# A change to a kernel

A Trainium2 kernel in raw Bass. Each change is traced through the code before it is run; then its result is given, and at the end why.

## The inputs

From the reference program:

~~~python
D_MODEL = 1024
BATCH = 1
SEQ = 1024
DEPTH = 2
DEC_BATCH = 8
DEC_SEQ = 1
PAST_LEN = 2048
PAGE_SIZE = 128
N_A = (DEPTH + 1) // 2
N_B = DEPTH - N_A
A_HEADS = 4
A_INNER = D_MODEL
A_HDIM = A_INNER // A_HEADS
CONV_W = 4
A_CHUNK = 128
B_GROUPS = ((128, 1), (512, 4), (2048, 16))
N_GROUPS = len(B_GROUPS)
B_HEADS = 4
B_HDIM = D_MODEL // 8
B_WIDTH = B_HEADS * B_HDIM
B_BLOCK = 128
N_MEM = 256
M_HEADS = 4
M_HDIM = D_MODEL // 8
M_WIDTH = M_HEADS * M_HDIM
ROPE_THETA = 10000.0
EPS = 1e-6
A_IN = 3 * A_INNER + 2 * M_WIDTH
B_IN = N_GROUPS * B_WIDTH + B_WIDTH + 2 * M_WIDTH
KV_B = N_GROUPS * 2 * B_WIDTH
kernel_name = 'yoco_mlstm_dilated_attn_step'
~~~

The reference program's inputs, by name, type and shape:

~~~text
x_prompt: float32 [1, 1024, 1024]
x_sample: float32 [8, 1, 1024]
mem_prompt: float32 [1, 256, 1024]
state_conv: float32 [1, 8, 3, 1024]
state_C: float32 [1, 8, 4, 256, 256]
state_n: float32 [1, 8, 4, 256]
state_m: float32 [1, 8, 4]
cache_win0: float32 [8, 128, 2, 4, 128]
cache_win1: float32 [8, 512, 2, 4, 128]
cache_win2: float32 [8, 2048, 2, 4, 128]
cache_mem_kv: float32 [2, 8, 256, 2, 4, 128]
g_pre: float32 [2, 1024]
g_post: float32 [2, 1024]
w_in_a: float32 [1, 1024, 4096]
conv_w_a: float32 [1, 4, 1024]
conv_b_a: float32 [1, 1024]
w_q_a: float32 [1, 4, 256, 256]
w_k_a: float32 [1, 4, 256, 256]
w_v_a: float32 [1, 4, 256, 256]
w_if_a: float32 [1, 3072, 8]
b_if_a: float32 [1, 8]
g_hn_a: float32 [1, 1024]
skip_a: float32 [1, 1024]
w_out_a: float32 [1, 1536, 1024]
g_kv: float32 [1024]
w_kv_b: float32 [1024, 3072]
w_in_b: float32 [1, 1024, 3072]
w_out_b: float32 [1, 1024, 1024]
w_mkv: float32 [2, 1024, 1024]
~~~

## The kernel

This version passes the check below. Parts that the changes do not touch are left out, as marked.

~~~python
import itertools
from contextlib import ExitStack
import concourse.bass as bass
from concourse import mybir
F32 = mybir.dt.float32
BF16 = mybir.dt.bfloat16
ALU = mybir.AluOpType
ACT = mybir.ActivationFunctionType
AX = mybir.AxisListType
P = 128
T = 1024
NS = 8
W = T + NS
SEG = W // 3
D = 1024
KT = D // P
H = 4
HP = H * NS
CH = 128
NCH = T // CH
NMEM = 256
# ... lines 22 to 24 left out
NEG = -1e30
# ... lines 26 to 31 left out
        self.sem, self.n = sem, 0
    def up(self, by=1):
        self.n += by
        return self.sem
def build(nc, a, o):
    with ExitStack() as ctx:
# ... lines 38 to 40 left out
        def sig(name):
            if name not in signals:
                signals[name] = Signal(ctx.enter_context(nc.semaphore(name)))
            return signals[name]
        HT = sb("HT", [P, KT * W])
        BIG = sb("BIG", [P, 24 * W])
        WT = 1040
        WK = sb("WK", [P, 8 * WT])
        SLOT = 1536
        NSLOT = 3
        RING = sb("RING", [P, NSLOT * SLOT])
        TRIG = sb("TRIG", [P, 2 * W])
        CST = sb("CST", [P, C_END])
        VEC = sb("VEC", [P, KT, NROW])
        XTRA = sb("XTRA", [P, NCH * 3 * CH])
# ... lines 56 to 96 left out
        COEF = SM[:, 132:132 + 96].rearrange("p (i k) -> p i k", k=3)
# ... lines 98 to 160 left out
        for x, first in (("zg", 3), ("qm", 4), ("zm", 5)):
# ... lines 162 to 164 left out
        ITEM = {it["name"]: n for n, it in enumerate(items)}
# ... lines 166 to 189 left out
        def released(n):
            kind, v = items[n]["release"]
# ... lines 192 to 196 left out
        def load_item(sp, name):
# ... lines 198 to 201 left out
            at = (n % NSLOT) * SLOT
# ... lines 203 to 211 left out
        def ring(name):
            at = (ITEM[name] % NSLOT) * SLOT
# ... lines 214 to 320 left out
        def stage0_act(act):
# ... lines 322 to 325 left out
            def memory_out(l):
                act.wait_ge(sig("memkv_steps").sem, KT * (l + 1))
                for nt in range(2):
                    at = 22 * W if l == 0 else 0
# ... lines 330 to 431 left out
        def stage1_act(act):
# ... lines 433 to 465 left out
            tiles = BIG[:, :].rearrange("p (h i w) -> p i h w", h=H, i=6)
# ... lines 467 to 570 left out
        DD = WK[:, 6184:6440].rearrange("p (b n) -> p b n", b=2)
# ... lines 572 to 575 left out
        DEN = SM[:, 392:396].rearrange("p (b x) -> p b x", b=2)
        NU = NCH * H
        def qk_view(h, x, c):
            at = (h * 6 + 2 * x) * W
# ... lines 580 to 659 left out
        def stage2_act(act):
# ... lines 661 to 663 left out
            for n in range(NU + 2):
# ... lines 665 to 678 left out
                if n < NU:
# ... lines 680 to 686 left out
                    nc.scalar.activation(KW[:, b, :], PS[:, 2 + b, 0:256], ACT.Copy,
                                         scale=DD[:, b, P - 1:P]).then_inc(sig("kw_ready").up(), 1)
                if 1 <= n <= NU:
# ... lines 690 to 693 left out
                    nc.scalar.activation(HN[:, u % 2, :], PS[:, 4 + u % 2, 0:256], ACT.Copy,
                                         scale=DEN[:, u % 2, 1:2]).then_inc(sig("hn_ready").up(), 1)
# ... lines 696 to 841 left out
        def pair_load(sp, i):
            h, b, buf = i // NS, i % NS, i % 3
# ... lines 844 to 849 left out
        def pair_store(sp, i):
            h, b, buf = i // NS, i % NS, i % 3
# ... lines 852 to 854 left out
        def pair_pool(pool, i):
            buf = i % 3
# ... lines 857 to 864 left out
        def pair_act(act, i):
            act.wait_ge(sig("prod_done").sem, i + 1)
            nc.scalar.activation(CTP[:, i % 3, :], CTP[:, i % 3, :], ACT.Copy,
                                 scale=COEF[:, i, 2:3]).then_inc(sig("c_decayed").up(), 1)
        def pair_dve(dve, i):
            h, b, buf = i // NS, i % NS, i % 3
# ... lines 871 to 897 left out
                    .then_inc(sig("out_weights_loaded").sem, 16)
# ... lines 899 to 967 left out
        def stage3_dve(dve):
# ... lines 969 to 997 left out
            for h in range(H):
# ... lines 999 to 1021 left out
                gate = TRIG[:, 0:2 * W] if h == 0 else BIG[:, (h * 6 + 2) * W:(h * 6 + 4) * W]
# ... lines 1023 to 1025 left out
                                        ALU.add).then_inc(sig("values_summed").up(), 1)
            center(3)
# ... lines 1028 to 1034 stand in the diff
            at = 0
            for what, size in (("scores", nt * HP), ("cols", 4), ("row", nt * P + nt), ("turned", 2 * nt * HP),
                               ("diag", nt * HP), ("qk", nt * HP)):
                m[what] = misc[:, at:at + size]
                at += size
            SMP[name] = dict(nt=nt, base=base, values=None, key=key, value=value, query=query, tiles=tiles, queries=queries,
                             prods=prods, m=m, free=free, new=new, bank=bank, scale=scale, by_tile=by_tile)
        def unit_of(c, n):
            return (n % NS, n // NS) if c["by_tile"] else (n // c["nt"], n % c["nt"])
        def small_product(name, part):
            c = SMP[name]
            if c["bank"] is None:
                n = f"{part}{name}"
# ... lines 1048 to 1055 stand in the diff
            return SMP[name]["values"][value_buffer(name, b)]
        def value_loaded(name, b):
            return tile_loaded[value_buffer(name, b)].sem, LOADS[name, "value", b]
        def count_loads():
            n = [0] * 4
# ... lines 1061 to 1074 stand in the diff
                    buf = query_buffer(name, k)
                    if loads_query(name, k):
# ... lines 1077 to 1100 stand in the diff
        def values_used(name, b):
            return sig("values_used").sem, 7 * SMP[name]["order"] + b + 1
        def value_load(sp, name, b):
            c = SMP[name]
            depth = len(c["values"])
            if b >= depth:
                sp.wait_ge(*values_used(name, b - depth))
            else:
                sp.wait_ge(*products_before(name, c["nt"] * NS))
                if name == "A" and b == depth - 1:
                    sp.wait_ge(sig("key_sums").sem, c["base"] + c["nt"] * NS)
            s = tile_loaded[value_buffer(name, b)].sem
            for t in range(c["nt"]):
# ... lines 1114 to 1120 stand in the diff
                pool.wait_ge(*key_loaded(name, n))
# ... lines 1122 to 1128 stand in the diff
            sc = c["m"]["scores"].rearrange("p (t h b) -> p t h b", t=c["nt"], h=H)
            for n in units:
                b, t = unit_of(c, n)
                u = c["base"] + n
                dve.wait_ge(sig("key_products").sem, u + 1)
                nc.vector.tensor_reduce(
                    sc[:, t, :, b:b + 1], c["prods"][n % len(c["prods"])].rearrange("p (h d) -> p h d", h=H), AX.X, ALU.add).then_inc(sig("key_sums").up(), 1)
        def samples_new_dve(dve, name):
            c = SMP[name]
# ... lines 1138 to 1143 left out
        def samples_dve(dve, name):
            c = SMP[name]
            m, nt = c["m"], c["nt"]
# ... lines 1147 to 1152 left out
            nc.vector.tensor_scalar(cols[:, 0:1], cols[:, 0:1], c["scale"], None, ALU.mult).then_inc(sig("sample_max").up(), 1)
            dve.wait_ge(sig("sample_exp").sem, c["order"] + 1)
# ... lines 1155 to 1164 left out
        def sample_out_dve(dve, name, finish):
            dve.wait_ge(sig("sample_out_done").sem, SMP[name]["order"] + 1)
            finish(PS[:, 7, 0:HP])
        def samples_act(act, name):
            c = SMP[name]
            m, nt = c["m"], c["nt"]
# ... lines 1171 to 1178 left out
        def samples_turned_act(act, name):
            c = SMP[name]
            m, nt = c["m"], c["nt"]
# ... lines 1182 to 1184 left out
            nc.scalar.activation(m["turned"][:, 0:n], PS[:, s, 0:n], ACT.Copy).then_inc(read.up(), 1)
        def samples_pe(pe, name):
            c = SMP[name]
            m, nt = c["m"], c["nt"]
# ... lines 1189 to 1191 left out
            pe.wait_ge(sig("key_sums").sem, c["base"] + nt * NS)
# ... lines 1193 to 1200 left out
        def samples_turned_pe(pe, name):
            c = SMP[name]
            m, nt = c["m"], c["nt"]
# ... lines 1204 to 1206 left out
            pe.wait_ge(sig("sample_probs").sem, c["order"] + 1)
            for t in range(nt):
                last = nc.tensor.transpose(PS[:, s, t * HP:(t + 1) * HP], m["row"][0:HP, t * P:(t + 1) * P],
                                           ident[0:HP, 0:HP])
            if c["new"]:
                last = nc.tensor.matmul(PS[:, s, nt * HP:2 * nt * HP], ones[0:HP, :], m["diag"][0:HP, :],
                                        start=True, stop=True)
            last.then_inc(ready.up(), 1)
        def sample_values_dve(dve, name, b):
            c = SMP[name]
            nt = c["nt"]
            v = value_tiles(name, b)
            if b == 0:
# ... lines 1220 to 1234 stand in the diff
            for h in range(H):
                last = nc.tensor.matmul(PS[:, 7, h * NS + b:h * NS + b + 1], v[0][:, h * P:(h + 1) * P],
# ... lines 1237 to 1249 left out
        MEM_A, MEM_B = -1, 3
# ... lines 1251 to 1262 left out
        MEM = {MEM_A: Memory(XTRA[:, 0:2048], XTRA[:, 2048:3072], 2, 3, 6),
               MEM_B: Memory(TRIG[:, 0:2048], WK[:, 7168:8192], 16, 4, 1)}
        def memory_samples(name, l, base, order, tiles, queries, prods, q_row, free, bank=None, misc=TRIG[:, 0:1024]):
            kv = a["cache_mem_kv"][l].rearrange("b (t p) x h d -> b t p x (h d)", p=P)
            samples(name, 2, base, key=lambda b, t: kv[b, t, :, 0, :], value=lambda b, t: kv[b, t, :, 1, :],
                    query=lambda b, t: qs_d[q_row].rearrange("(h b) d -> b h d", b=NS)[b],
                    tiles=tiles, queries=queries, prods=prods, misc=misc, free=free, bank=bank)
            SMP[name].update(order=order)
# ... lines 1271 to 1282 left out
                    cols4(z_tile, stride_z, T, W), ALU.mult).then_inc(sig("sample_out_read").up(), 1)
# ... lines 1284 to 1287 left out
        def count(name, n):
            return sig(name).sem, n
        def unit(g, s):
            return 16 * (g + 1) + s
        def scaled_steps(g, s):
            return s if g == MEM_A else 16 + s
        def memory_keys_pe(pe, g):
            pe.wait_ge(sig("memory_loaded").sem, 16 if g == MEM_A else 32)
            for h in range(H):
                for t in range(2):
                    at = (h % 2) * NMEM + t * P
# ... lines 1299 to 1332 left out
        def step_pe(pe, g, s):
            u = unit(g, s)
            if s < 16:
                i, pair = s // 2, s % 2
# ... lines 1337 to 1340 left out
                    pe.wait_ge(sig("rotated").sem, 8 * g + 6 + 2 * s)
# ... lines 1342 to 1346 left out
                bank = PS[:, 3 + u % 2, :]
# ... lines 1348 to 1370 left out
            if s >= 2:
                w, i, pair = u - 2, (s - 2) // 2, s % 2
# ... lines 1373 to 1378 left out
                    pe.wait_ge(sig("yd_blocks").sem, 8)
                    pe.wait_ge(sig("sample_out_read").sem, 2)
# ... lines 1381 to 1391 left out
                last.then_inc(sig("out_ready").up(), 1)
                yield
        def step_act(act, g, s):
            u = unit(g, s)
            if s < 16:
                nk = nk_of(g, s // 2)
                act.wait_ge(*count("max_ready", u + 1))
                if s >= 2:
                    act.wait_ge(*count("probs_turned", u - 1))
# ... lines 1401 to 1411 left out
            if 1 <= s <= 16:
                w, nk = u - 1, nk_of(g, (s - 1) // 2)
                act.wait_ge(*count("probs_turned", w + 1))
                if s >= 3:
                    act.wait_ge(*count("out_ready", w - 1))
                nc.scalar.activation(PROB_T[:, w % 2, 0:2 * nk], PS[:, 5, 0:2 * nk],
                                     ACT.Copy).then_inc(sig("turned_copied").up(), 1)
        def step_dve(dve, g, s):
            u = unit(g, s)
            if s < 16:
# ... lines 1422 to 1429 stand in the diff
                dve.wait_ge(*count("probs_ready", u + 1))
                inv = INV[:, 2 * s:2 * s + 2]
# ... lines 1432 to 1437 left out
            if s >= 2:
                w, i, pair = u - 2, (s - 2) // 2, s % 2
                ps = PS[:, 6 + w % 2, 0:2 * P]
                dve.wait_ge(*count("out_ready", w + 1))
                if g in MEM:
                    m = MEM[g]
# ... lines 1444 to 1449 stand in the diff
            return [s for s in range(18) if 1 + 2 * s // 3 == x]
        def sample_memory_out(q_tile, z_tile, stride_q, stride_z, reader):
            def finish(ps):
                nc.vector.tensor_tensor(
                    cols4(q_tile, stride_q, T, W), ps.rearrange("p (h b) -> p h b", h=H),
                    cols4(z_tile, stride_z, T, W), ALU.mult).then_inc(sig("sample_out_read").up(), 1)
# ... lines 1456 to 1501 left out
        def stage4_act(act):
# ... lines 1503 to 1511 left out
            for x in range(SEG0 + 1):
                for s in steps_a(x):
                    step_act(act, MEM_A, s)
                if x < SEG0:
                    act.wait_ge(sig("projections_done").sem, x + 1)
                    at = x % 3 * SEG
# ... lines 1518 to 1527 left out
            act.dma_start(OUT["A"].post, a["g_post"][0].partition_broadcast(P)).then_inc(sig("late_weights_loaded").sem, 16)
# ... lines 1529 to 1563 left out
        OUT = {
# ... lines 1565 to 1600 left out
        def block_products(pe, x, i, kts, after=lambda kt: None):
# ... lines 1602 to 1635 left out
        def columns_at(x, n):
            return KT * "AB".index(x) + n + 1
        def columns_turn(pe, x, n, blocks):
            pe.wait_ge(sig("columns_copied").sem, columns_at(x, n))
            for i in blocks:
                lo = (BLOCKS[i] - 6) * P
                rows = rows_of(BLOCKS[i])
                last = nc.tensor.transpose(PS[0:rows, BANKS[i] + n // 4, (n % 4) * P:(n % 4 + 1) * P],
# ... lines 1644 to 1650 stand in the diff
            slots = VALUE_SLOTS[x]
            def value(i):
# ... lines 1653 to 1656 left out
            def turns(at):
                def after(kt):
                    for i in at.get(kt, ()):
# ... lines 1660 to 1687 left out
            pe.wait_ge(sig("sample_out_read").sem, order + 1)
# ... lines 1689 to 1771 left out
        def block_dve(dve, x, i):
# ... lines 1773 to 1781 left out
            for half in range(2):
                at = slice(half * 512, (half + 1) * 512)
# ... lines 1784 to 1790 left out
        def block_norm_dve(dve, x, i):
            c, n = OUT[x], rows_of(BLOCKS[i])
# ... lines 1793 to 1797 left out
                    .then_inc(sig("block_normed").up(), 1)
        def block_all_dve(dve, x, i):
# ... lines 1800 to 1806 stand in the diff
            for b in range(first, second):
                sample_values_dve(dve, x, b)
            block_all_dve(dve, x, 1)
            for b in range(second, NS):
# ... lines 1811 to 1836 left out
        def out_sp(sp, x):
            for i in range(NB):
# ... lines 1839 to 1841 left out
                if x == "A" and i == 2:
                    sp.wait_ge(sig("sample_out_read").sem, 1)
# ... lines 1844 to 1848 left out
        def stage5_pe(pe):
            def free0(pe):
                pe.wait_ge(sig("projections_copied").sem, SEG0)
            def free1(pe):
                pe.wait_ge(*count("out_read", unit(MEM_A, 16)))
            out_pe(pe, "A", free0, free1, (sig("out_weights_loaded").sem, 128), (sig("late_weights_loaded").sem, 80))
# ... lines 1855 to 1862 left out
            scale_pair(pool, 1)
        def stage5_dve(dve):
# ... lines 1865 to 1870 stand in the diff
        SQB = XTRA[:, 1536:1632].rearrange("p (g n) -> p g n", g=3)
        ROWS_QK, ROWS_V = XTRA[0:HP, 640:896], SM[0:HP, 0:P]
# ... lines 1873 to 1884 left out
        RAW, TURN = 16, 18
# ... lines 1886 to 1889 left out
        NPROD = len(ORDER)
        NUNIT = 2 * len(PAIRS)
        SLOTS = NPROD * NUNIT
# ... lines 1893 to 1981 left out
        def complete(engine, u):
            engine.wait_ge(*summed(u, C12))
            engine.wait_ge(*copied(u, 1))
        def dest(u):
            t = RAW if turns_by_angle(u) else DEST[kind_of(u).rstrip("012") if kind_of(u)[0] == "v" else kind_of(u)] + 2 * (u // 2 % 2)
            return t, t + 1
        def banks(u):
            return u % 2, 1 - u % 2, 2
# ... lines 1990 to 2014 stand in the diff
            return 2 * P if (a == 0 and i > 0) or (a == 1 and i % 2 == 1) else P
        def mask_of(a, i):
# ... lines 2017 to 2019 left out
            return both if nk_of(a, i) == 2 * P else both.rearrange("p (x n) -> p x n", x=2)[:, :, P:2 * P]
        def stat_of(a, s):
# ... lines 2022 to 2028 stand in the diff
            n = 0
            for gg in range(g + 1):
# ... lines 2031 to 2034 left out
        def block_of(g, i, ap):
            if g == 1:
                return ap[i // 2], slice(i % 2 * P, (i % 2 + 1) * P)
# ... lines 2038 to 2041 left out
        def output_rows(g, i):
            w, rows = block_of(g, i, merge_d.rearrange("(j r) g n -> g r j n", r=CLASSES[g])[g])
            return w[rows]
        def turned_v(g, h, i):
            x, rows = block_of(g, i, [natural(big(v_tile(h), 0, T), CLASSES[g])[:, :, r] for r in range(CLASSES[g])])
            return x[:, rows]
# ... lines 2048 to 2063 stand in the diff
        def store_rows(sp, g, i):
            if i not in OWN[g]:
                return
            kn = OWN[g].index(i)
# ... lines 2068 to 2076 stand in the diff
            sp.dma_start(MERGE[c % 2], merge_d[c * P:(c + 1) * P]).then_inc(sig(f"merge{c % 2}_loaded").sem, 16)
        def layer_b_sp(sp):
# ... lines 2079 to 2085 left out
            for x in range(SLOTS):
                p = x // (2 * NPROD) + 1
                if x % (2 * NPROD) == 0 and 2 <= p < len(PAIRS):
# ... lines 2089 to 2101 stand in the diff
                    for g in range(3):
                        sp.dma_start(STATS[:, :, g, :], merge_d.rearrange("(c p) g n -> p c g n", p=P)[:, :, g, 512:520],
# ... lines 2104 to 2111 stand in the diff
                    if c + 2 < 8:
                        load_merge(sp, c + 2)
                for b in values_at(x - 3):
                    if b + 2 < NS:
# ... lines 2116 to 2128 stand in the diff
                value_load(sp, "B", b)
            sp.wait_ge(sig("ym_ready").sem, 8)
            for i in range(2):
                load_x(sp, "B", i)
# ... lines 2133 to 2138 stand in the diff
            kind, pair, gi = kind_of(u), u // 2 % 2, u % 2
            g, d = int(kind[1]), CLASSES[int(kind[1])]
            pool.wait_ge(sig("turned_by_angle").sem, rotated_before(u + 1))
            if kind[0] == "k" and pair == 0 and gi == 0 and g > 0:
                pool.wait_ge(*count("scores_ready", unit(g - 1, 16)))
            j0, j1 = 512 * gi // d, 512 * (gi + 1) // d
            for x in range(2):
                h = 2 * pair + x
# ... lines 2147 to 2152 left out
            last.then_inc(sig("rotated").up(), 1)
# ... lines 2154 to 2178 left out
        def turn_pe(pe, g, i):
            n = 8 * g + i
            if i == 0:
                complete(pe, first_unit(f"v{g}") + 3)
                pe.wait_ge(sig("rotated").sem, 8 * g + 4)
                if g > 0:
                    pe.wait_ge(*count("out_read", unit(g - 1, 16)))
# ... lines 2186 to 2194 left out
        def query_rows_d_pe(pe, g):
            pe.wait_ge(sig("rotated").sem, 8 * g + 8)
# ... lines 2197 to 2200 left out
        def merged_turn_pe(pe, c):
            pe.wait_ge(sig("merged").sem, c + 1)
            if c >= 2:
                pe.wait_ge(sig("yd_blocks").sem, c - 1)
            elif c == 0:
                pe.wait_ge(*count("out_read", unit(2, 16)))
# ... lines 2207 to 2210 left out
        def woven_pe(pe, x):
# ... lines 2212 to 2218 left out
                yield
            if x == TURN_MKV:
# ... lines 2221 to 2227 stand in the diff
                pe.wait_ge(sig("yd_blocks").sem, 8)
                memory_query_pe(pe, 1)
                yield
            for g, s in steps_at(x):
                yield from step_pe(pe, g, s)
            if x == SCORES_D:
                samples_pe(pe, "D")
                yield
            if x == PROBS_D:
# ... lines 2237 to 2266 left out
        def product_pe(pe, x, woven):
            u, j = x // NPROD, x % NPROD
            a_bank, b_bank, c_bank = banks(u)
            bank = (a_bank, b_bank, a_bank, b_bank, c_bank, a_bank, c_bank)[j]
# ... lines 2271 to 2290 left out
                pe.wait_ge(sig("yd_ready").sem, 1)
            def free1(pe):
                pe.wait_ge(*count("out_read", unit(MEM_B, 16)))
            weights = sig("out_weights_loaded").sem, 256
# ... lines 2295 to 2306 left out
        def query_rows_d_act(act, g):
# ... lines 2308 to 2310 left out
                act.wait_ge(sig("query_rows_saved_d").sem, 16 * g)
# ... lines 2312 to 2314 left out
            nc.scalar.activation(ROWS_V, PS[0:HP, 7, 2 * P:3 * P], ACT.Copy).then_inc(sig("query_rows_read").up(), 1)
            act.wait_ge(sig("query_rows_read").sem, g + 2)
            act.dma_start(qs_d[2 + g], ROWS_QK[:, 0:P]).then_inc(sig("query_rows_saved_d").sem, 16)
# ... lines 2318 to 2321 left out
        def product_copy_act(act, x):
# ... lines 2323 to 2327 left out
            kind = kind_of(u)
            act.wait_ge(*product_done(u, j))
            if j == 0:
                first = u - first_unit(kind)
                if turns_by_angle(u):
                    if rotated_before(u) >= 2:
                        act.wait_ge(sig("rotated").sem, rotated_before(u) - 1)
# ... lines 2335 to 2341 left out
                elif first == 0:
                    if kind == "zg":
                        act.wait_ge(sig("rows_turned").sem, 24)
                        act.wait_ge(sig("values_moved").sem, 3)
                    elif kind == "qm":
                        act.wait_ge(sig("rotated").sem, 24)
                    else:
# ... lines 2349 to 2354 stand in the diff
                act.wait_ge(sig("shares_steps").sem, 2)
# ... lines 2356 to 2362 stand in the diff
                if x == 2:
                    block_norm_act(act, "A", 8)
# ... lines 2365 to 2370 left out
                if x == TURN_MKV:
                    for i in (6, 7):
                        act.wait_ge(*out_stored(2, i))
# ... lines 2374 to 2376 left out
                if x == QUERY_B:
                    act.wait_ge(sig("new_rows_saved").sem, 16 * 24)
# ... lines 2379 to 2406 stand in the diff
            memory_silu_act(act, MEM_B)
            samples_act(act, "B")
            samples_turned_act(act, "B")
            out_act(act, "B")
            for kn in last_two(2):
                act.wait_ge(*kn_stored(2, kn))
        def product_sum_dve(dve, x):
            u, j = x // NPROD, x % NPROD
            if not 0 <= x < SLOTS or j in (0, 2):
# ... lines 2416 to 2452 left out
        def shares_dve(dve):
# ... lines 2454 to 2472 left out
            for g in range(3):
                ins = nc.vector.tensor_tensor(SHARE[:, :, g, :], SHARE[:, :, g, :], top, ALU.mult)
# ... lines 2475 to 2481 stand in the diff
                    last = nc.vector.scalar_tensor_tensor(out=y, in0=x, scalar=SHARE[:, c, g, h:h + 1], in1=y,
                                                          op0=ALU.mult, op1=ALU.add)
# ... lines 2484 to 2487 left out
        def gate_dve(dve, c):
# ... lines 2489 to 2492 left out
            nc.vector.tensor_tensor(cols4(0, 1, lo, hi), PS[:, 5 + c % 2, :].rearrange("p (h n) -> p h n", h=H),
                                    cols4(v_tile(0), 1, lo, hi), ALU.mult).then_inc(sig("yd_blocks").up(), 1)
        def layer_b_dve(dve):
# ... lines 2496 to 2498 left out
            def windows_out(ps):
# ... lines 2500 to 2509 left out
                ins.then_inc(sig("sample_out_read").up(), 1)
                dve.wait_ge(sig("sample_out_read").sem, 2)
                nc.vector.tensor_tensor(cols4(0, 1, T, W), y.rearrange("p (h b) -> p h b", h=H), cols4(v_tile(0), 1, T, W),
                                        ALU.mult).then_inc(sig("yd_ready").up(), 1)
# ... lines 2514 to 2516 left out
            for x in range(SLOTS + 4):
# ... lines 2518 to 2523 left out
                if 5 <= x < 8:
                    if x == 5:
# ... lines 2526 to 2532 stand in the diff
                if u >= 0 and x < SLOTS and turns_by_angle(u):
                    if j == 0:
# ... lines 2535 to 2537 left out
                samples_scores_dve(dve, "D", keys_at(x))
                if x == SCORES_D - 1:
# ... lines 2540 to 2554 stand in the diff
            for n in b_keys:
                samples_scores_dve(dve, "B", [n])
            samples_dve(dve, "B")
            out_dve(dve, "B", sample_memory_out(16, 4, 1, 1, "B"))
        with nc.Block() as block:
            @block.sync
            def _(sp):
# ... lines 2562 to 2572 left out
                for i in (7, 8):
                    sp.wait_ge(*rows_saved("B", i))
# ... lines 2575 to 2623 left out
def constants():
# ... lines 2625 to 2634 left out
    pair = np.where((j <= i) & (i // 64 == j // 64), 0.0, NEG)
# ... lines 2636 to 2638 left out
    half = P // 2
# ... lines 2640 to 2651 left out
    for name, value in [(n, _np.ascontiguousarray(inputs[n])) for n in _INS] + list(constants().items()):
# ... lines 2653 to 2659 left out
~~~

## The check

Each version is built for the chip and then run in the instruction-level simulator with its race detector on. The run must end, and the outputs must be finite and agree with the reference within bounds. A version can fail by a data race, a semaphore race, a deadlock, NaN or inf, wrong values, a read of memory that it has not written, or a refusal by the build. The simulator fills memory that was never written with NaN and refuses most reads of bytes that still belong to an earlier tile. The race detector takes semaphore waits and drains, with what follows from them, as order. Queue order serves between TensorE's matmuls and transposes, except in the row-tile case below; on another engine it does not order a compute instruction's write after an earlier compute instruction's read, whatever the distance. It also counts as data races, when nothing orders them, two engines on one PSUM bank and 32-partition quadrant, reads included; two matmuls from different row tiles of one tiling mode into one bank and quadrant; and two Pool instructions in which different Q7 cores both read or both write the same 16 partitions, the cores being counted from each operand's start partition. A wait on an engine's compute instruction covers its earlier compute instructions. Most reads of SBUF or PSUM bytes last written under another tensor's name are refused, padding included.

## Change 1, to the kernel above

~~~diff
--- before.py
+++ after.py
@@ -1028,7 +1028,7 @@
             finish(3)
         SMP = {}
         tile_loaded = [sig(f"tile{n}_loaded") for n in range(4)]
-        query_loaded = [sig(f"query{n}_loaded") for n in range(2)]
+        query_loaded = [sig(f"query{n}_loaded") for n in range(3)]
         def samples(name, nt, base, key, value, query, tiles, queries, prods, misc, free, new=None, bank=None,
                     scale=SCALE, by_tile=False):
             m = {}
@@ -1048,8 +1048,14 @@
                 return slot_of(n), job_done, done(n), job_read["act"], read_of(n)[1]
             return c["bank"], sig("small_products"), c["small"][part], sig("small_read"), c["small"][part]
         LOADS = {}
+        def whole_group(name, n):
+            return name == "D" and n >= 2 * NS
+        def key_buffer(name, n):
+            return (len(SMP[name]["tiles"]) + (n - 2 * NS) // 4) if whole_group(name, n) else n % len(SMP[name]["tiles"])
+        def key_tile(name, n):
+            return LATE_KEYS[:, n - 2 * NS, :] if whole_group(name, n) else SMP[name]["tiles"][key_buffer(name, n)]
         def key_loaded(name, n):
-            return tile_loaded[n % len(SMP[name]["tiles"])].sem, LOADS[name, "key", n]
+            return tile_loaded[key_buffer(name, n)].sem, LOADS[name, "key", n]
         def value_buffer(name, b):
             return b % len(SMP[name]["values"])
         def value_tiles(name, b):
@@ -1061,14 +1067,15 @@
             for name in "ADB":
                 c = SMP[name]
                 for k in range(c["nt"] * NS):
-                    buf = k % len(c["tiles"])
-                    n[buf] += 16
+                    buf = key_buffer(name, k)
+                    if not whole_group(name, k) or k % 4 == 0:
+                        n[buf] += 16
                     LOADS[name, "key", k] = n[buf]
                 for b in range(NS):
                     buf = value_buffer(name, b)
                     n[buf] += 16 * c["nt"]
                     LOADS[name, "value", b] = n[buf]
-            n = [0] * 2
+            n = [0] * 3
             for name in "ADB":
                 c = SMP[name]
                 for k in range(c["nt"] * NS):
@@ -1077,24 +1084,39 @@
                         n[buf] += 16
                     LOADS[name, "query", k] = n[buf]
         def query_buffer(name, n):
+            if name == "D":
+                return (n - 2 * NS) % 3 if whole_group(name, n) else 0
             return (n // per_query(name)) % len(SMP[name]["queries"])
         def per_query(name):
             return SMP[name]["nt"] if name == "B" else 1
         def loads_query(name, n):
             return n % per_query(name) == 0
+        def query_held(name, n):
+            if name == "D":
+                return max(2 * NS, n - 2) if whole_group(name, n) else n
+            return n - (len(SMP[name]["queries"]) - 1) * per_query(name)
         def products_before(name, n):
             return sig("key_products").sem, SMP[name]["base"] + n
         def sample_load(sp, name, n):
             c = SMP[name]
-            nb, nq, per = len(c["tiles"]), len(c["queries"]), per_query(name)
-            if n >= nb:
-                sp.wait_ge(*products_before(name, n - nb + 1))
             b, t = unit_of(c, n)
-            sp.dma_start(c["tiles"][n % nb], c["key"](b, t)).then_inc(tile_loaded[n % nb].sem, 16)
+            if n == 2 * NS and name == "D":
+                sp.wait_ge(sig("rotated").sem, 24)
+                for half in range(2):
+                    at = slice(4 * half, 4 * half + 4)
+                    sp.dma_start(LATE_KEYS[:, at, :], wins[2][at, :, 0, :].rearrange("b p n -> p b n"))\
+                        .then_inc(key_loaded(name, n + 4 * half)[0], 16)
+            elif not whole_group(name, n):
+                nb = len(c["tiles"])
+                if n >= nb:
+                    sp.wait_ge(*products_before(name, n - nb + 1))
+                sp.dma_start(key_tile(name, n), c["key"](b, t)).then_inc(key_loaded(name, n)[0], 16)
             if not loads_query(name, n):
                 return
-            if n >= nq * per:
-                sp.wait_ge(*products_before(name, n - (nq - 1) * per))
+            if name == "D" and n % NS == 0:
+                sp.wait_ge(sig("query_rows_saved_d").sem, 16 * (n // NS + 1))
+            if query_held(name, n) > 0:
+                sp.wait_ge(*products_before(name, query_held(name, n)))
             buf = query_buffer(name, n)
             sp.dma_start(c["queries"][buf].rearrange("p (h d) -> p h d", h=H),
                          c["query"](b, t).partition_broadcast(P)).then_inc(query_loaded[buf].sem, 16)
@@ -1114,7 +1136,7 @@
                 sp.dma_start(value_tiles(name, b)[t], c["value"](b, t)).then_inc(s, 16)
         def samples_pool(pool, name, units):
             c = SMP[name]
-            nb, npr = len(c["tiles"]), len(c["prods"])
+            npr = len(c["prods"])
             for n in units:
                 u = c["base"] + n
                 buf = query_buffer(name, n)
@@ -1122,7 +1144,7 @@
                 pool.wait_ge(query_loaded[buf].sem, LOADS[name, "query", n])
                 if n >= npr:
                     pool.wait_ge(sig("key_sums").sem, u - npr + 1)
-                nc.gpsimd.tensor_tensor(c["prods"][n % npr], c["tiles"][n % nb],
+                nc.gpsimd.tensor_tensor(c["prods"][n % npr], key_tile(name, n),
                                         c["queries"][buf], ALU.mult).then_inc(sig("key_products").up(), 1)
         def samples_scores_dve(dve, name, units):
             c = SMP[name]
@@ -1220,15 +1242,27 @@
                 _, _, _, read, n_read = small_product(name, "sp")
                 dve.wait_ge(read.sem, n_read)
             dve.wait_ge(*value_loaded(name, b))
-            for t in range(nt):
+            for t in range(1 if name == "D" else nt):
                 p = c["m"]["turned"][:, t * HP:(t + 1) * HP].rearrange("p (h b) -> p h b", h=H)[:, :, b:b + 1]
                 x = v[t].rearrange("p (h d) -> p h d", h=H)
                 last = nc.vector.tensor_tensor(x, x, p.to_broadcast([P, H, P]), ALU.mult)
             for t in range(1, nt):
                 last.then_inc(step.up(), 1)
                 dve.wait_ge(step.sem, step.n)
+                if name == "D" and t == 1:
+                    dve.wait_ge(*scaled_by_act("value", b))
                 last = nc.vector.tensor_tensor(v[0], v[0], v[t], ALU.add)
             last.then_inc(sig("values_weighted").up(), 1)
+        def sample_values_act(act, name, b):
+            c = SMP[name]
+            v = value_tiles(name, b)
+            act.wait_ge(*value_loaded(name, b))
+            for t in range(1, c["nt"]):
+                for h in range(H):
+                    x = v[t][:, h * P:(h + 1) * P]
+                    at = t * HP + h * NS + b
+                    last = nc.scalar.activation(x, x, ACT.Copy, scale=c["m"]["turned"][:, at:at + 1])
+            last.then_inc(sig("scaled_by_act").up(), 1)
         def sample_values_pe(pe, name, b):
             pe.wait_ge(sig("values_weighted").sem, NS * SMP[name]["order"] + b + 1)
             v = value_tiles(name, b)
@@ -1422,8 +1456,6 @@
                 i, nk = s // 2, nk_of(g, s // 2)
                 negmax, total = stat_of(g, s)
                 dve.wait_ge(*count("scores_ready", u + 1))
-                if g not in MEM and s % 2 == 0 and (g > 0 or i >= 2):
-                    dve.wait_ge(*(out_stored(g, i - 2) if i >= 2 else out_stored(g - 1, 6 + i)))
                 nc.vector.tensor_reduce(negmax, PS[:, 3 + u % 2, 0:2 * nk].rearrange("p (x n) -> p x n", x=2),
                                         AX.X, ALU.max, negate=True).then_inc(sig("max_ready").up(), 1)
             if g in MEM and s < 16:
@@ -1444,6 +1476,10 @@
                     dst = tiles4(m.q0, m.stride)[:, 2 * pair:2 * pair + 2, i * P:(i + 1) * P]
                     ins = nc.vector.tensor_copy(dst, ps.rearrange("p (h n) -> p h n", h=2))
                 else:
+                    if pair == 0 and (g > 0 or i >= 2):
+                        dve.wait_ge(*(out_stored(g, i - 2) if i >= 2 else out_stored(g - 1, 6 + i)))
+                    if pair == 1:
+                        nc.vector.tensor_copy(OUTR[:, i % 2, 512:520], ROWSTAT[:, i % 4, :])
                     ins = nc.vector.tensor_copy(OUTR[:, i % 2, 2 * P * pair:2 * P * (pair + 1)], ps)
                 ins.then_inc(sig("out_read").up(), 1)
         def steps_a(x):
@@ -1644,7 +1680,7 @@
                                            COLUMNS[:, n, lo:lo + rows], ident)
                 if n == KT - 1:
                     last.then_inc(sig("block_products").up(), 1)
-        VALUE_SLOTS = {"A": {(1, 2): 0, (1, 4): 1, (1, 6): 2, (0, 9): 3, (0, 11): 4, (1, 9): 5, (1, 11): 6, (2, 1): 7},
+        VALUE_SLOTS = {"A": {(1, 2): 0, (1, 3): 1, (1, 5): 2, (1, 6): 3, (0, 8): 4, (0, 9): 5, (0, 11): 6, (1, 8): 7},
                        "B": {(0, 6): 0, (1, 4): 1, (1, 7): 2, (2, 0): 3, (2, 1): 4, (2, 3): 5, (2, 5): 6, (2, 7): 7}}
         def out_pe(pe, x, free0, free1, weights0, weights1):
             c, order = OUT[x], SMP[x]["order"]
@@ -1800,7 +1836,7 @@
             block_dve(dve, x, i)
             block_norm_dve(dve, x, i)
         def out_dve(dve, x, sample_out):
-            first, second = (5, 8) if x == "A" else (2, 5)
+            first, second = (8, 8) if x == "A" else (2, 5)
             for b in range(first):
                 sample_values_dve(dve, x, b)
             block_all_dve(dve, x, 0)
@@ -1865,6 +1901,7 @@
             out_dve(dve, "A", sample_memory_out(2, 3, 6, 6, "A"))
         COS, SIN = TRIG[:, 0:W], TRIG[:, W:2 * W]
         OUTR = WK[:, 7168:8208].rearrange("p (b n) -> p b n", b=2)
+        ROWSTAT = WK[:, 8208:8240].rearrange("p (b n) -> p b n", b=4)
         KN = [PROB[:, x, :] for x in range(2)]
         VN = BIG[:, 8 * W:8 * W + 4096].rearrange("p (i n) -> p i n", i=8)
         MERGE = [BIG[:, 8 * W + 1560 * x:8 * W + 1560 * (x + 1)].rearrange("p (g n) -> p g n", g=3) for x in range(2)]
@@ -1990,25 +2027,25 @@
         def ranges(u):
             return BOUNDS[u % 2]
         def step_slot(a, s):
-            if a < 3:
-                return 84 * (a + 1) + 5 + 5 * s // 3
-            return 313 + 3 * s // 2
+            if a < 2:
+                return 84 * (a + 1) + 5 + 2 * s
+            return 257 + 3 * s // 2 if a == 2 else 315 + 4 * s // 3
         def steps_at(x):
             return [(a, s) for a in range(4) for s in range(18) if step_slot(a, s) == x]
         def turns_at(x):
             return [(g, i) for g in range(3) for i in range(8) if 84 * g + 61 + 11 * i // 4 == x]
         def key_slot(n):
             g, j = n // NS, n % NS
-            return 84 * (g + 1) + 20 + 7 * j if g < 2 else 266 + 3 * j
+            return 84 * (g + 1) + 20 + 7 * j if g < 2 else 265 + 2 * j
         def keys_at(x):
             return [n for n in range(3 * NS) if key_slot(n) == x]
         def queries_at(x):
             return [g for g in range(3) if 84 * (g + 1) + 5 == x]
         def values_at(x):
-            return [b for b in range(NS) if 292 + 2 * b == x]
+            return [b for b in range(NS) if 286 + 3 * b == x]
         def merged_at(x):
-            return [c for c in range(8) if 291 + 2 * c == x]
-        SHARES, SCORES_D, PROBS_D, TURN_MKV, QUERY_B, B_KEYS = 287, 288, 291, 311, 312, 313
+            return [c for c in range(8) if 292 + 5 * c // 2 == x]
+        SHARES, SCORES_D, PROBS_D, TURN_MKV, QUERY_B, B_KEYS = 284, 283, 285, 314, 315, 316
         def nk_of(a, i):
             if a in MEM:
                 return NMEM
@@ -2022,7 +2059,7 @@
             i, pair = s // 2, s % 2
             if a in MEM:
                 return NMAX[:, 2 * s:2 * s + 2], TOTAL[:, 2 * s:2 * s + 2]
-            return tuple(OUTR[:, i % 2, at + 2 * pair:at + 2 * pair + 2] for at in (512, 516))
+            return tuple(ROWSTAT[:, i % 4, at + 2 * pair:at + 2 * pair + 2] for at in (0, 4))
         def out_stored(g, i):
             return sig(f"outputs{i % 2}_saved").sem, 16 * (4 * g + i // 2 + 1)
         def kn_stored(g, kn):
@@ -2048,16 +2085,18 @@
         wins = [a[f"cache_win{g}"].rearrange("b (r d) x h e -> b r d x (h e)", d=STRIDES[g])[:, :, 0]
                 for g in range(3)]
         FREE_B = [WK[:, 3072:3584], WK[:, 3584:4096], BIG[:, 23 * W + 24:23 * W + 536], XTRA[:, 2560:3072]]
+        LATE_KEYS = BIG[:, RAW * W:RAW * W + 4096].rearrange("p (b n) -> p b n", b=NS)
+        LATE_B = [BIG[:, 8 * W + 6144 + 512 * n:8 * W + 6144 + 512 * (n + 1)] for n in range(4)]
         MISC_B = XTRA[:, 1632:2560]
         samples("D", 3, 16, key=lambda b, t: wins[t][b, :, 0, :], value=lambda b, t: wins[t][b, :, 1, :],
                 query=lambda b, t: qs_d[2 + t].rearrange("(h b) d -> b h d", b=NS)[b],
-                tiles=FREE_B[0:2], queries=FREE_B[2:3], prods=FREE_B[3:4], misc=MISC_B, free=None,
+                tiles=FREE_B[0:2], queries=[FREE_B[2], FREE_B[0], FREE_B[1]], prods=FREE_B[3:4], misc=MISC_B, free=None,
                 new=(lambda t: SQB[:, t, :].rearrange("p (h b) -> p h b", h=H), lambda t: KVS[:, t, 0, :],
                      lambda t: KVS[:, t, 1, :]), bank=3, scale=1.0, by_tile=True)
         SMP["D"].update(order=1, small=dict(ss=3, sp=4),
                         values=[[WK[:, at:at + 512] for at in (4096, 4608, 5120)],
                                 [WK[:, at:at + 512] for at in (5632, 3072, 3584)]])
-        memory_samples("B", 1, 40, 2, FREE_B[0:2], FREE_B[2:3], FREE_B[3:4], 1, None, bank=6, misc=MISC_B)
+        memory_samples("B", 1, 40, 2, FREE_B[0:2] + LATE_B[0:2], [FREE_B[2], LATE_B[2]], [FREE_B[3], LATE_B[3]], 1, None, bank=6, misc=MISC_B)
         SMP["B"].update(small=dict(ss=5, sp=6),
                         values=[[WK[:, at:at + 512], WK[:, at + 512:at + 1024]] for at in (4096, 5120, 0, 1024)])
         count_loads()
@@ -2068,9 +2107,9 @@
             sp.wait_ge(sig("rows_copied").sem, 8 * g + i + 1)
             for x, src in ((0, KN[kn % 2]), (1, VN[:, i, :])):
                 sp.dma_start(window_rows(g, i, x), src).then_inc(sig(f"window_rows{kn % 2}_stored").sem, 16)
-        def store_outputs(sp, g, i):
-            sp.wait_ge(*count("out_read", unit(g, 2 * i + 2)))
-            sp.dma_start(output_rows(g, i), OUTR[:, i % 2, :]).then_inc(sig(f"outputs{i % 2}_saved").sem, 16)
+        def store_outputs(act, g, i):
+            act.wait_ge(*count("out_read", unit(g, 2 * i + 2)))
+            act.dma_start(output_rows(g, i), OUTR[:, i % 2, :]).then_inc(sig(f"outputs{i % 2}_saved").sem, 16)
         def load_merge(sp, c):
             if c >= 2:
                 sp.wait_ge(sig("merged_turned").sem, c - 1)
@@ -2089,13 +2128,11 @@
                     load_pair(sp, p)
                 for g, i in turns_at(x - 1):
                     store_rows(sp, g, i)
-                for w, s in steps_at(x - 1):
-                    if w < 3 and s >= 3 and s % 2 == 1:
-                        store_outputs(sp, w, (s - 3) // 2)
-                for n in keys_at(x + 6):
-                    if n % NS == 0:
-                        sp.wait_ge(sig("query_rows_saved_d").sem, 16 * (n // NS + 1))
+                for n in keys_at(x + 5):
                     sample_load(sp, "D", n)
+                if x == SHARES - 1:
+                    for b in range(2):
+                        value_load(sp, "D", b)
                 if x == SHARES:
                     for i in (6, 7):
                         sp.wait_ge(*out_stored(2, i))
@@ -2104,8 +2141,6 @@
                                      allow_slow_non_contiguous=True).then_inc(sig("layer_b_constants").sem, 16)
                     for c in range(2):
                         load_merge(sp, c)
-                    for b in range(2):
-                        value_load(sp, "D", b)
                     sp.wait_ge(sig("rotated").sem, 24)
                     load_memory_kv(sp, 1, MEM_B)
                 for c in merged_at(x - 4):
@@ -2116,13 +2151,17 @@
                         value_load(sp, "D", b + 2)
                 if x >= B_KEYS:
                     if x == B_KEYS:
+                        sp.wait_ge(sig("yd_blocks").sem, 8)
+                        sp.wait_ge(sig("yd_ready").sem, 1)
                         sp.wait_ge(sig("query_rows_saved").sem, 32)
-                        sp.wait_ge(sig("sample_out_read").sem, 2)
-                    if x % 3 == 1:
+                    if x % 2 == 0:
                         for n in itertools.islice(b_units, 2):
                             sample_load(sp, "B", n)
             for n in b_units:
                 sample_load(sp, "B", n)
+            sp.wait_ge(sig("key_sums").sem, SMP["B"]["base"] + 2 * NS)
+            for n in range(6, KT):
+                load_piece(sp, n)
             sp.wait_ge(*count("out_ready", unit(MEM_B, 16)))
             sp.wait_ge(*product_done(NUNIT - 1, NPROD - 1))
             for b in range(4):
@@ -2133,6 +2172,9 @@
             for b in range(4, NS):
                 value_load(sp, "B", b)
             out_sp(sp, "B")
+        def load_piece(engine, n):
+            engine.dma_start(OUT["B"].piece(n), a["w_out_b"][0][n * P:(n + 1) * P, :])\
+                .then_inc(sig("out_weights_loaded").sem, 16)
         def rotated_before(u):
             return sum(1 for n in range(u) if turns_by_angle(n))
         def move(pool, u):
@@ -2221,7 +2263,7 @@
                 pe.wait_ge(sig("small_read").sem, 4)
                 memory_keys_pe(pe, MEM_B)
                 yield
-            for c in merged_at(x - 4):
+            for c in merged_at(x - 3):
                 merged_turn_pe(pe, c)
                 yield
             if x == QUERY_B:
@@ -2349,6 +2391,9 @@
                         act.wait_ge(*count("scores_ready", unit(2, 16)))
             nc.scalar.activation(big(n2 if j == 0 else n1, lo, mid), PS[:, banks(u)[0], 0:mid - lo],
                                  ACT.Copy).then_inc(sig("projections_copied").up(), 1)
+        def scaled_by_act(kind, n):
+            order = [(what, k) for x in range(SLOTS) for what, at in (("merge", merged_at), ("value", values_at)) for k in at(x)]
+            return sig("scaled_by_act").sem, order.index((kind, n)) + 1
         def merged_act(act, c):
             act.wait_ge(sig(f"merge{c % 2}_loaded").sem, 16 * (c // 2 + 1))
             if c == 0:
@@ -2356,7 +2401,7 @@
             for h in range(H):
                 y = MERGE[c % 2][:, 0, h * P:(h + 1) * P]
                 last = nc.scalar.activation(y, y, ACT.Copy, scale=SHARE[:, c, 0, h:h + 1])
-            last.then_inc(sig("merge_scaled").up(), 1)
+            last.then_inc(sig("scaled_by_act").up(), 1)
         def layer_b_act(act):
             for x in range(SLOTS + 4):
                 product_copy_act(act, x - 1)
@@ -2379,28 +2424,34 @@
                     memory_query_act(act, 1)
                 for g, s in steps_at(x):
                     step_act(act, g, s)
+                for w, s in steps_at(x - 1):
+                    if w < 3 and s >= 3 and s % 2 == 1:
+                        store_outputs(act, w, (s - 3) // 2)
                 if x == SCORES_D:
                     samples_act(act, "D")
-                if x == SHARES + 3:
+                if x == SHARES + 6:
                     act.wait_ge(sig("shares_steps").sem, 1)
                     nc.scalar.activation(SHARE, SHARE, ACT.Exp).then_inc(sig("tables_applied").up(), 1)
                 if x == PROBS_D:
                     samples_turned_act(act, "D")
+                h = x - SHARES - 7
+                if h == 0:
                     complete(act, first_unit("zg") + 3)
-                h = x - PROBS_D
                 if 0 <= h < H:
                     z = big(v_tile(h))
                     nc.scalar.activation(z, z, ACT.Silu).then_inc(sig("tables_applied").up(), 1)
                 for c in merged_at(x):
                     merged_act(act, c)
+                for b in values_at(x):
+                    if b == 0:
+                        act.wait_ge(sig("small_read").sem, 4)
+                    sample_values_act(act, "D", b)
                 n = x - QUERY_B - 4
                 if n == 0:
                     act.wait_ge(sig("yd_blocks").sem, 8)
                     act.wait_ge(sig("yd_ready").sem, 1)
-                if n >= 0 and n % 2 == 0 and n // 2 < KT:
-                    n //= 2
-                    act.dma_start(OUT["B"].piece(n), a["w_out_b"][0][n * P:(n + 1) * P, :])\
-                        .then_inc(sig("out_weights_loaded").sem, 16)
+                if n >= 0 and n % 2 == 0 and n // 2 < 6:
+                    load_piece(act, n // 2)
             complete(act, NUNIT - 1)
             act.wait_ge(*product_done(NUNIT - 1, NPROD - 1))
             act.dma_start(OUT["B"].post, a["g_post"][1].partition_broadcast(P)).then_inc(sig("late_weights_loaded").sem, 16)
@@ -2475,7 +2526,7 @@
             ins.then_inc(sig("shares_steps").up(), 1)
             dve.wait_ge(sig("shares_steps").sem, 2)
         def merge_dve(dve, c):
-            dve.wait_ge(sig("merge_scaled").sem, c + 1)
+            dve.wait_ge(*scaled_by_act("merge", c))
             for g in (1, 2):
                 for h in range(H):
                     y, x = (MERGE[c % 2][:, n, h * P:(h + 1) * P] for n in (0, g))
@@ -2526,7 +2577,7 @@
                         h_copied(dve, NB)
                     for t in ((T1,), (T2,), (T3, T4))[x - 5]:
                         h_sum(dve, 1, t)
-                for c in merged_at(x - 5):
+                for c in merged_at(x - 4):
                     gate_dve(dve, c)
                 for g, s in steps_at(x):
                     step_dve(dve, g, s)
@@ -2540,15 +2591,15 @@
                     samples_new_dve(dve, "D")
                 if x == SCORES_D:
                     samples_dve(dve, "D")
-                if x == SHARES + 3:
+                if x == SHARES + 6:
                     shares_dve(dve)
-                for c in merged_at(x):
+                for c in merged_at(x - 1):
                     merge_dve(dve, c)
-                for b in values_at(x):
+                for b in values_at(x - 1):
                     sample_values_dve(dve, "D", b)
                 if x == QUERY_B - 1:
                     sample_out_dve(dve, "D", windows_out)
-                if B_KEYS + 4 <= x < SLOTS and x % 3 == 1:
+                if B_KEYS + 4 <= x < SLOTS and x % 2 == 1:
                     for n in itertools.islice(b_keys, 2):
                         samples_scores_dve(dve, "B", [n])
             memory_gate_dve(dve, MEM_B)
~~~

### Trace

1. Hunks in order.
- `query_loaded` grows to three semaphores.
- New `whole_group`, `key_buffer`, `key_tile`: D keys 16..23 sit in `LATE_KEYS` on `tile_loaded[2]`, `[3]`.
- `count_loads` follows; `query_buffer`, `query_held` rotate D queries over three buffers.
- `sample_load`: two grouped DMAs, `query_rows_saved_d` wait moved in. `samples_pool` uses `key_tile`.
- `sample_values_dve` scales only tile 0 for D; new `sample_values_act` scales tiles 1, 2.
- `step_dve`: `out_stored` wait moves to the output copy; new copy `ROWSTAT` to `OUTR[..., 512:520]`; `stat_of` points at `ROWSTAT`.
- `VALUE_SLOTS["A"]`, `out_dve` split (8, 8).
- Slot functions and constants move.
- `LATE_KEYS`, `LATE_B`; B gets 4 tiles, 2 queries, 2 prods.
- `store_outputs` moves from SP to ACT; D value loads move earlier; B_KEYS waits change; pieces 6, 7 load on SP.
- `merge_scaled` becomes `scaled_by_act`; the merge, gate and turn slots move.

2. Counts. D keys 0..15 use buffers 0, 1; 16..19 use buffer 2 and 20..23 buffer 3, with one +16 at k=16 and k=20, matching the two DMAs on `key_loaded(name, n + 4 * half)[0]`. D values use buffers 0, 1. B keys use n%4. Can a B increment on `tile_loaded[2]` meet D's wait? B loads follow `yd_ready`, after all D products, so they cannot.

3. D queries. For n<16 the buffer is 0 and held = n, the old `n - (nq - 1) * per` with nq=1.
- n=16: buffer 0, held 16, products 0..15 done.
- n=17: `FREE_B[0]`, held 16; its last key reader is n=14.
- n=18: `FREE_B[1]`, held 16; last reader n=15.
- n=19: buffer 0, held 17, which covers product 16.
- n=23: buffer 1, held 21, which covers product 20.
`FREE_B[0:2]` are also D values buffer 1 (3072, 3584). `value_load` for b=1 waits `products_before(name, 24)`, which closes that overlap.

4. `LATE_KEYS` is BIG 16W..16W+4096 = 16512..20608, tiles 16..19 (RAW, TURN). The load stands at x+5=265, so x=260, behind `rotated` >= 24, the last Pool move out of those tiles. Who writes there next? `dest` gives `DEST[kind]` for zg, qm, zm, and `sample_memory_out(16, 4, ...)` places qm at tile 16. With SLOTS 4 units of 7 per kind, zg spans 252..279 and qm starts at 280. The ACT copy for qm runs at slot 281 behind `act.wait_ge(sig("rotated").sem, 24)`. Pool reads key 23 at slot 277 in program position, and the printed waits do not tie the ACT write to it. `MEM_B` has q0=16 and z0=4, which agrees with qm at 16.

5. Testing step 4. The loop order is `("zg", 3), ("qm", 4), ("zm", 5)`; the wait branch decides less than the unit order in `PAIRS`, whose lines are left out. With 12 units per group, slot 84g+61 for turns and `complete(pe, first_unit("v g") + 3)`, v is not last in the group; 9 kinds fill 0..251, leaving three kinds to 336. `complete(act, first_unit("zg") + 3)` stood at slot 291 before, and `zg` waits `rows_turned` 24. The "else" kind waits `scores_ready` unit(2,16), reached at step 15 of a=2, slot 257+22=279, and writes tile 4. The "qm" kind waits only for the raw tiles to be free. So zm fits slot 280 at the earliest. `memory_query_pe` at QUERY_B=315 and MEM_B steps from 315 need qm complete by then, which rules out qm as the last kind (308..335). The order zg, qm, zm puts zm at 308, consistent with `memory_silu_act` after the loop. Thus qm occupies 280..307 and its first copy is `product_copy_act(act, 280)` at ACT slot 281.

6. What has ACT waited on by slot 281? `product_done(u, 0)` from PE slot 280, plus step waits. PE's `key_sums` wait for D comes in `samples_pe` at x == SCORES_D = 283, later. The route through DVE: `step_act(2, s)` waits `max_ready` u+1. Step slots for a=2: s=14 at 278, s=15 at 279, s=16 at 281. On DVE, `step_dve` precedes `samples_scores_dve(dve, "D", keys_at(x))` in a slot. At 279 the `max_ready` of s=15 is issued after the slot-277 wait for `key_products` of key 22, and before the wait for key 23. ACT therefore knows products up to 22 at slot 279. At slot 281 `product_copy_act` comes first in the loop, before `step_act` s=16.

7. Route through PE. `step_pe` s=16 at slot 281 and s=17 at 282 wait on DVE counts; slot 280 has no step. PE's s=15 at 279 may wait on `out_read` of earlier steps, issued no later than DVE slot 279's `step_dve`, still before key 23's wait. `product_pe(280)` bank waits on sums from unit 39 (slots 273..279) are left out. `product_sum_dve` for x=279 (j=6) likely runs at DVE slot 280 or so, after key 23's wait, but its bank is c_bank=2, while j=0 uses a_bank.

8. Bytes. Key 23 is `LATE_KEYS[:, 7, :]` = 16512+3584..+4096 = 20096..20608, within tile 19 (19608..20640), columns 488..1000. The `dest` of the qm units is 16+2*(u//2%2): units 40, 41 write tiles 16, 17; units 42, 43 write tiles 18, 19 from slot 294. This corrects step 4's alarm. Tiles 16, 17 end at 18576, offset 2064, holding keys 16..19 and the first 16 columns of key 20, all covered by the slot-279 chain of step 6. Tiles 18, 19 are written after `samples_act` at 283, which follows PE's `key_sums` wait. The overlap closes.

9. `ROWSTAT` = WK 8208..8240, under 8320. The new copy at pair 1, s=2i+3, reads negmax written by DVE and totals written by ACT. `out_ready` w+1 follows `turned_copied`, after ACT's exp, which waited `max_ready`; the reads are ordered. The write to `OUTR[:, i%2, 512:520]` follows the `out_stored` wait at pair 0, and the next instruction's `out_read` covers it.
Reuse: block i+4 writes negmax on DVE at s=2i+8. The simulator needs a wait over the copy. ACT's `store_outputs(i)` waits `out_read` unit(g, 2i+2), which is the pair-1 count, and DVE waits `out_stored(g, i)` at s=2i+6 before s=2i+8. ACT's total write follows its own wait. Across groups `out_stored(g-1, 6+i)` arrives at s=2, while s=0 reuses row 0 from block 4, stored and awaited at s=14. Closed.

10. Slot order near SHARES. `store_outputs(2, 7)`: s=17 at 282, issued on ACT at 283 before `samples_act`. SP at 283 waits products 24, loads values, at 284 waits the stores. ACT exp at 290, `shares_dve` 290, merge c=0 at 292. Values: ACT 286+3b, DVE one later; `turned` read follows `small_read` >= 4. `scaled_by_act` order (merge, then value) matches ACT's loop. At 292 ACT holds merge 0 then value 2, whose load needs `values_used` b=0 from PE, placed in unchanged or omitted lines. Merge c+2 loads at SP slot m(c)+4, PE turns at m(c)+3; ACT needs it at m(c)+5. `gate_dve` at 296 follows silu at 291..294. Value 7 on DVE at 308 precedes 314. No cycle appears.

11. `LATE_B` = 14400..16448, below 16W, inside the `w_out_b` area by the moved loads; pieces 6, 7 wait B `key_sums` 56, and B loads wait `yd_blocks`, `yd_ready`. `OUT["B"].piece` is left out. A's eight values before block 0 on DVE match PE slots ending at (1, 8); the placement code is omitted.

12. No fault is established. The riskiest new access is the qm copy over `LATE_KEYS`, closed by `max_ready` of step (2, 15) and `samples_pe`'s `key_sums` wait. A race in omitted lines remains possible. The forecast is a pass.

Verdict before the run: it passes the check (chance of passing: 62 in 100).

### Result

The version failed with a data race.

~~~text
RaceCondition: Single-core race (core 0)
WRITE(WK) without proper synchronization with prior op READ(WK) which is PE instruction #3867, but this WRITE is only synchronized with PE instructions through #3861. The current op is SDMA packets on HWDGE queue of SP (qSPDynamicHW) engines 0,1,2,3,4,5,6,7,8,9,10,11,12,13,14,15 (#378 on engine 0).
Prior Instruction I-11803 :  PE Matmult wait:S[turned_copied]>=63 out=[dt.float32@PS_set+2560:[[4096, 128], [1, 128]]] in=[dt.float32@CST_set:[[1152, 128], [1, 128]], dt.float32@WK_set+4608:[[8320, 128], [1, 128]]] start_tensor_calc=True stop_tensor_calc=True is_transpose=True tile_size=(128, 128) tile_position=(0, 0) 
Current Instruction I-686 :  SP DMACopy out=[dt.float32@WK_set+4608:[[8320, 128], [1, 512]]] in=[dt.float32@in_cache_win1_set+512:[[4096, 128], [1, 512]]] queue=qSPDynamicHW mode=Copy oob_is_err=True cce_op=AluOpType.bypass single_packet=False ant_dge_precooked=True  update:S[tile0_loaded]+=16
~~~

## Trying a fix

The write is `value_load(sp, "D", 0)`: `tile0_loaded`, the tile at WK 4608, from `in_cache_win1`. The unordered read is a PE transpose from WK 4608 into PSUM column 2560, bank 5. Its wait `turned_copied` >= 63 fits unit 63, step (2, 15), so WK 4608 is likely `PROB`'s second buffer. The change moved the load ahead of `out_stored(2, i)`. At `SHARES - 1` only `products_before("D", 24)` precedes it, which orders Pool's reads, not this turn. The repair must cover the turn and unit 63's output matmul, since `PROB_T` likely lies under 5120 and 5632 of the same value tiles. `out_ready` at `unit(2, 16)` = 64 is raised after both; `probs_turned` would leave the matmul open. The wait precedes both loads, keeping them ahead of the stores.

~~~diff
--- before.py
+++ after.py
@@ -2132,4 +2132,5 @@
                     sample_load(sp, "D", n)
                 if x == SHARES - 1:
+                    sp.wait_ge(*count("out_ready", unit(2, 16)))
                     for b in range(2):
                         value_load(sp, "D", b)
~~~

PE raises `out_ready` 64 at step (2, 17), slot 282; SP waits at 283. PE queue order puts unit 63's turn before that increment, so both WK reads are covered. SP already waits at 284 for `out_stored(2, 7)`, which follows the same step, so a new cycle is unlikely. No count or space changes. The remaining risk is a second fault hidden behind this one, in the moved slots, `LATE_B`, `ROWSTAT` or the left-out PE value lines. Chance of passing: 73 in 100.

The patched version passed the check.

The pass confirms that the added wait orders the transpose before the load; the patched version was not run on a chip. It is a cure, though the tiles at 3072 and 3584, already freed by the key products, now wait too. "keeping them ahead of the stores" holds only of SP's `out_stored` waits: nothing orders the loads before the stores that ACT issues. `PROB` and `PROB_T` were placed by guess, since the lines that define them are left out; the report itself shows the read at WK 4608.

## Why change 1 failed

A write after another engine's read must be ordered by semaphore waits or drains, or by what follows from them; the check states this. Before the change SP had that order twice: `store_outputs(sp, 2, 7)` stood in its own queue and waited for `out_read` 64, which follows `out_ready` 64, and `out_stored(2, 7)` follows that store. The change moved the stores to ACT and the loads above the `out_stored` waits. With the stores left on SP, the wait for `out_read` 64 would still stand before the loads at slot 283. The Trainium skill, "Trainium Architecture — The Big Picture", calls unsynchronised concurrent access to the same memory a real hazard, so a chip could transpose value rows instead of probabilities (not run).

The trace in hindsight. Step 10 stood on the fault: "SP at 283 waits products 24, loads values, at 284 waits the stores." It went on to look for a cycle and never asked what the waits for the stores had ordered. It also put `store_outputs(2, 7)` on ACT without asking which wait SP lost by that. Step 3 closed only the `FREE_B[0:2]` overlap (3072, 3584); 4096, 4608, 5120 and 5632 were not checked for earlier readers.

The printed code showed the gap. The diff removes the loads from the `x == SHARES` branch, where they stood below those waits. The B loads, which start at `WK[:, 4096...]`, stand behind `sp.wait_ge(*count("out_ready", unit(MEM_B, 16)))`, which suggests that attention steps use that area. Group 2's steps 16 and 17 sit at slots 281 and 282, after 279, the slot of the last key.

Step 12 misjudged the risk: the access to fear was this load, not the qm copy over `LATE_KEYS`. What step 3 says of its overlap does hold, by the wait for 24 products.

To carry over. When a DMA load is moved earlier in its queue, list every wait that it jumps over, every wait that the same change takes out of that queue, and what each implied transitively. Then check, for every destination range and not only the newly shared ones, that the remaining waits still cover its last reader and writer.
